# A change to a kernel

A Trainium2 kernel in Tile. Each change is traced through the code before it is run; then its result is given, and at the end why.

## The inputs

From the reference program:

~~~python
D_MODEL = 1024
BATCH = 1
SEQ = 256
DEPTH = 2
MEM_LEN = 256
BLOCK_Q = 128
H_A = 8
DH_A = 64
DC_A = 128
H_IDX = 8
DH_IDX = 64
TOPK_MAX = 256
H_SB = 8
DH_SB = 64
C_CONV = 512
CONV_W = 3
W_A = H_A * DH_A
W_SB = H_SB * DH_SB
W_BRANCH = 512
N_BRANCH = 3
H_X = 4
DH_X = 128
D_FF = 2816
N_BUCKETS = 32
MAX_DISTANCE = 128
DN_ALPHA = (2 * DEPTH) ** 0.25
DN_BETA = (8 * DEPTH) ** -0.25
LN_EPS = 1e-5
N_LN = 4
SPLITS = (W_A, DC_A, H_IDX * DH_IDX, DH_IDX, H_IDX, W_SB, W_SB, W_SB,
          C_CONV, C_CONV, C_CONV, D_MODEL, D_MODEL, D_MODEL)
P_TOTAL = sum(SPLITS)
GRID_W = 64
CTX_LEN = 256
N_EVEN = (DEPTH + 1) // 2
N_ODD = DEPTH // 2
MIX_WIDTH = D_MODEL
DA_HEADS = 4
DA_DK = 64
DA_DV = 2 * DA_DK
MLA_HEADS = 4
MLA_NOPE = 128
MLA_ROPE = 64
MLA_V = 128
MLA_Q_LORA = 256
MLA_KV_LORA = 128
EV_IN = 3 * DA_HEADS * 2 * DA_DK + MLA_Q_LORA + MLA_KV_LORA + MLA_ROPE
NA_HEADS = 16
NA_DH = 64
NA_KH = 8
NA_KW = 16
D_FF_2 = -(-8 * D_MODEL // (3 * 256)) * 256
Q_BLOCK = 128
def setup_inputs(seed=0):
    out = dict(first_inputs(seed))
    for name, value in second_inputs(seed + 1).items():
        if name != "x":
            out[name + "_2"] = value
    return out
def setup_inputs(seed=0):
    import zlib
    import numpy as np
    out = dict(_drawn_inputs(seed))
    spreads = {}
    factors = {'b_gate': 8.0,
     'kv_norm_g': 8.0,
     'rel_bias': 8.0,
     'norm_mix_g_2': 3.995,
     'da_q_g_2': 6.94,
     'da_k_g_2': 8.0,
     'da_lq1_2': 64.0,
     'da_lk1_2': 64.0,
     'da_lq2_2': 8.0,
     'da_lk2_2': 8.0,
     'da_out_g_2': 3.253,
     'mla_q_a_g_2': 8.0,
     'mla_kv_a_g_2': 8.0,
     'mla_q_g_2': 8.0,
     'mla_k_g_2': 8.0,
     'mla_kr_g_2': 8.0,
     'na_q_g_2': 8.0,
     'na_k_g_2': 8.0,
     'na_rpb_2': 6.785}
    for name, (base, spread) in spreads.items():
        noise = np.random.default_rng([zlib.crc32(name.encode()), seed]).standard_normal(out[name].shape)
        drawn = base * np.exp(spread * noise) if base else spread * noise
        out[name] = __import__('jax').numpy.asarray(drawn.astype(out[name].dtype))
    for name, factor in factors.items():
        out[name] = (out[name] * factor).astype(out[name].dtype)
    return out
~~~

## The kernel

This version passes the check below. Parts that the changes do not touch are left out, as marked.

~~~python
import math
from contextlib import ExitStack, nullcontext
import numpy as np
import concourse.bass as bass
import concourse.tile as tile
from concourse import mybir
from concourse._compat import with_exitstack
F32 = mybir.dt.float32
F32R = mybir.dt.float32r
I32 = mybir.dt.int32
AF = mybir.ActivationFunctionType
ALU = mybir.AluOpType
AX = mybir.AxisListType
PSUM = bass.MemoryType.PSUM
DRAM = bass.MemoryType.DRAM
P = 128
D = 1024
KT = D // P
T = 256
NT = T // P
DFF = 2816
FT = DFF // P
DEPTH = 2
ALPHA = float((2 * DEPTH) ** 0.25)
LN_EPS = 1e-5
EPS = 1e-6
NEG = -1e30
NONCAUSAL = -3.0e38
TAKEN = -3.4e38
IDX_SCALE = float(8 ** -0.5 * 64 ** -0.5)
UNIT = 2048
RSQRT_SCALE = 2.0 ** (-13 / 27)
RSQRT_SEED = 1597463007.0 + round(-13 / 27 * 2 ** 23) - 2.0 ** 31
FILL = {
    "vs0": "111", "logits0": "111", "out0": "1", "q0": "111", "cross0": "1111", "crossend0": "3",
    "ffn": "111011101110111", "vs1": "111", "logits1": "111", "out1": "1", "q1": "111", "cross1": "1111",
    "crossend1": "3", "lat": "11111", "latctx": "21111101", "difctx": "11111111", "difx": "11111111",
    "latx": "00000001", "joint": "111", "od0": "1111", "od1": "1111", "od2": "11111111", "odd": "11111111",
}
class Split:
    def __init__(self, net, n):
        self.hs = [net.four(F32R) for _ in range(n // 4)]
        self.ls = [net.four(F32R) for _ in range(n // 4)]
    def h(self, k, c=slice(None)):
        return self.hs[k // 4][:, k % 4, c]
    def l(self, k, c=slice(None)):
        return self.ls[k // 4][:, k % 4, c]
    def put(self, net, i, c, y):
        net.split(self.hs[i][:, :, c], self.ls[i][:, :, c], y)
class Joint:
    def __init__(self, net):
        tile = lambda: net.k4(F32R).rearrange("p (s k t) -> p s k t", s=2, k=2)
        self.hs = [tile() for _ in range(KT // 2)]
        self.ls = [tile() for _ in range(KT // 2)]
    def h(self, k):
        return self.hs[k // 2][:, :, k % 2]
    def l(self, k):
        return self.ls[k // 2][:, :, k % 2]
class Stream:
    def __init__(self, joint, s):
        self.joint = joint
        self.s = s
    def h(self, k, c=slice(None)):
        return self.joint.hs[k // 2][:, self.s, k % 2, c]
    def l(self, k, c=slice(None)):
        return self.joint.ls[k // 2][:, self.s, k % 2, c]
    def put(self, net, i, c, y):
        for j in range(2):
            net.split(self.joint.hs[2 * i + j][:, self.s, :, c], self.joint.ls[2 * i + j][:, self.s, :, c],
                      y[:, 2 * j:2 * j + 2])
class Weights:
    def __init__(self, half, parts):
        self.half = half
        self.parts = parts
    def at(self, o, n):
        i, o = divmod(o, self.half)
        wh, wl = self.parts[i]
        return wh[:, o:o + n], wl[:, o:o + n]
class Net:
    def __init__(self, ctx, tc, I, out):
        self.tc = tc
        self.nc = tc.nc
        self.I = I
        self.out = out
        self.cp = ctx.enter_context(tc.tile_pool(name="cp", bufs=1))
        self.wp = ctx.enter_context(tc.tile_pool(name="wp", bufs=1))
        self.sp = ctx.enter_context(tc.tile_pool(name="sp", bufs=1))
        self.pp = ctx.enter_context(tc.tile_pool(name="pp", bufs=4, space=PSUM))
        self.dp = ctx.enter_context(tc.tile_pool(name="dp", bufs=1, space=DRAM))
        self.n = 0
        self.sides = []
        self.holds = [None]
        self.early = 0
# ... lines 94 to 96 left out
    def t(self, shape, tag, bufs, dt=F32, pool=None):
        self.n += 1
        return (pool or self.sp).tile(shape, dt, tag=tag, name=f"{tag}_{self.n}", bufs=bufs)
    def const(self, shape, name, dt=F32):
        return self.cp.tile(shape, dt, tag=name, name=name, bufs=1)
    def k4(self, dt=F32):
        return self.t([P, 1024], "k4", 20, dt)
    def k2(self, dt=F32):
        return self.t([P, 512], "k2", 7, dt)
    def k1(self, dt=F32):
        return self.t([P, 256], "k1", 6, dt)
    def a2(self, dt=F32):
        return self.t([P, 512], "a2", 8, dt)
    def a1(self, dt=F32):
        return self.t([P, 256], "a1", 4, dt)
    def four(self, dt=F32):
        return self.k4(dt).rearrange("p (k t) -> p k t", k=4)
    def ps(self, tag="pa"):
        self.n += 1
        return self.pp.tile([P, 512], F32, tag=tag, name=f"{tag}_{self.n}", bufs=4)
    def pj(self):
        return self.ps("pj")
    def load(self, dst, src):
        self.nc.sync.dma_start(dst, src)
    def weight(self, src, n, amid=None):
        half = n // 2 if n > UNIT // 2 else n
        parts = []
        for o in range(0, n, half):
            wf = self.t([P, UNIT // 2], "wf", 3, pool=self.wp)[:, :half]
            if not amid:
                self.load(wf, src[:, o:o + half])
            wh = self.t([P, UNIT // 2], "wh", 6, F32R, pool=self.wp)[:, :half]
            wl = self.t([P, UNIT // 2], "wl", 5, F32R, pool=self.wp)[:, :half]
            if len(self.holds) > 1 and self.early == 0:
                self.holds.pop(0)
                self.early = 2
            self.early -= 1
            if amid:
                for i, c in enumerate((slice(0, half // 2), slice(half // 2, half))):
                    self.load(wf[:, c], src[:, o:o + half][:, c])
                    self.split(wh[:, c], wl[:, c], wf[:, c])
                    next(amid, None)
            else:
                with self.after(self.holds[0]):
                    self.split(wh, wl, wf)
            parts.append((wh, wl))
        return Weights(half, parts)
    def side(self, n):
        while n > 0 and self.sides:
            try:
                next(self.sides[0])
                n -= 1
            except StopIteration:
                self.sides.pop(0)
    def skew(self, units, *stages, step=None):
        vals = [None] * len(units)
        for t in range(len(units) + len(stages) - 1):
            for n, stage in enumerate(stages):
                if 0 <= t - n < len(units):
                    vals[t - n] = stage(*units[t - n], vals[t - n])
                if n == 1 and step:
                    step(t)
    def finish(self, gen):
        if gen in self.sides:
            self.sides.remove(gen)
        for _ in gen:
            pass
    def fill(self, place):
        n = self.visits[place] = self.visits.get(place, -1) + 1
        self.side(int(FILL.get(place, "")[n:n + 1] or 0))
    def split(self, h, l, x):
        self.nc.scalar.copy(h, x)
        self.nc.vector.tensor_tensor(l, x, h.bitcast(F32), ALU.subtract)
    def mm3(self, ps, sh, sl, mh, ml, start, stop):
        mm = self.nc.tensor.matmul
        mm(ps, sh, mh, start=start, stop=False)
        mm(ps, sh, ml, start=False, stop=False)
        mm(ps, sl, mh, start=False, stop=stop)
    def colsA(self, ps, w, base, step, xs):
        m = ps.shape[0]
        for k in range(KT):
            wh, wl = w.at(base + k * step, m)
            self.mm3(ps, wh, wl, xs.h(k), xs.l(k), k == 0, k == KT - 1)
    def pair(self, src, xs):
        w = self.weight(src, UNIT)
        ps = self.pj()
        for c in range(2):
            self.colsA(ps[:, c * T:(c + 1) * T], w, c * KT * P, P, xs)
        return ps
    def groupB(self, src, width, streams, major=False, between=None, fill=None):
        todo = [(s, tb) for s in range(len(streams)) for tb in range(NT)]
        w = [self.weight(src[0], 4 * width, between)]
        w.append(self.weight(src[1], 4 * width))
        banks = {}
        for u, (s, tb) in ([(u, x) for x in todo for u in range(2)] if major else
                           [(u, x) for u in range(2) for x in todo]):
            c = slice(tb * P, (tb + 1) * P)
            if u == 0:
                banks[s, tb] = self.pj()
            ps = banks[s, tb]
            for k in range(4):
                j = 4 * u + k
                wh, wl = w[u].at(k * width, width)
                self.mm3(ps[:, :width], streams[s].h(j, c), streams[s].l(j, c), wh, wl, j == 0, j == KT - 1)
            if fill:
                self.fill(fill)
            if u == 1:
                yield s, tb, ps
    def rsqrt(self, v, n):
        V = self.nc.vector
        y = self.t([P, 32], "rq", 6)[:, :n]
        V.tensor_scalar(y.bitcast(I32), v.bitcast(I32), -0.5, RSQRT_SEED, ALU.mult, ALU.add)
        s = RSQRT_SCALE
        if n > 1:
            z = self.t([P, 32], "rq", 6)[:, :n]
            V.tensor_tensor(z, y, v, ALU.mult)
        for i in range(3):
            a = self.t([P, 32], "ra", 2)[:, :n]
            if n == 1:
                V.scalar_tensor_tensor(a, y, v, y, ALU.mult, ALU.mult)
            else:
                V.tensor_tensor(a, y, z, ALU.mult)
            y2 = self.t([P, 32], "rq", 6)[:, :n]
            V.scalar_tensor_tensor(y2, a, 3 * s * s, y, ALU.subtract, ALU.mult)
            if n > 1 and i < 2:
                z2 = self.t([P, 32], "rq", 6)[:, :n]
                V.scalar_tensor_tensor(z2, a, 3 * s * s, z, ALU.subtract, ALU.mult)
                z = z2
            y = y2
            s = 2 * s ** 3
        return y
    def warm(self, func, src):
        self.nc.scalar.activation(self.t([P, 1], "warm", 2), src[:, 0:1], func, scale=0.0)
    def transposes(self, blocks, tag="pa"):
        ps = self.ps(tag)
        for i, b in enumerate(blocks):
            self.nc.tensor.transpose(ps[:, i * P:(i + 1) * P], b, self.ident)
        return ps
    def layer_norm(self, x, tb, acc, scale, gb, eps, xs, after):
        nc = self.nc
        V = nc.vector
        r = x[tb]
        y = x[tb] = self.k4()
        halves = [slice(i * 512, (i + 1) * 512) for i in range(2)]
        rsum = self.t([P, 2], "rsum", 2)
        ss4 = self.t([P, 4], "ss", 2)
        ss, near = ss4[:, :3], ss4[:, 3:]
        for i, s in enumerate(halves):
            with self.after(after):
                V.scalar_tensor_tensor(r[:, s], r[:, s], scale, acc[i], ALU.mult, ALU.add, accum_out=rsum[:, i:i + 1])
            if i == 0:
                V.tensor_scalar(near, rsum[:, 0:1], -2.0 / D, None, ALU.mult)
            nc.scalar.activation(self.k2(), r[:, s], AF.Square, bias=near, accum_out=ss[:, i:i + 1])
        jk = self.t([P, 2], "jc", 2)
        both = self.t([P, 2], "nm", 2)
        nm, far = both[:, 0:1], both[:, 1:2]
        V.tensor_scalar(jk, rsum, -1.0 / D, 0.0, ALU.mult, ALU.add, accum_out=nm)
        V.tensor_tensor(far, nm, near, ALU.subtract)
        V.scalar_tensor_tensor(ss[:, 2:3], far, -float(D), far, ALU.mult, ALU.mult)
        V.scalar_tensor_tensor(y[:, halves[0]], r[:, halves[0]], nm, gb[0][:, halves[0]], ALU.add, ALU.mult)
        jk = self.t([P, 3], "jd", 2)
        ve = self.t([P, 1], "ve", 2)
        V.tensor_scalar(jk, ss, 1.0 / D, eps, ALU.mult, ALU.add, accum_out=ve)
        rs = self.rsqrt(ve, 1)
        c = slice(tb * P, (tb + 1) * P)
        for i, s in enumerate(halves):
            if i == 1:
                V.scalar_tensor_tensor(y[:, s], r[:, s], nm, gb[0][:, s], ALU.add, ALU.mult)
            z = V.scalar_tensor_tensor(y[:, s], y[:, s], rs, gb[1][:, s], ALU.mult, ALU.add)
            if xs is not None:
                ps = self.transposes([y[:, (4 * i + k) * P:(4 * i + k + 1) * P] for k in range(4)])
                xs.put(self, i, c, ps.rearrange("p (k t) -> p k t", k=4))
        return z.ins
    def after(self, ins):
        return nullcontext() if ins is None else self.tc.issue_after(ins)
    def held(self, holds):
        self.holds = [None, *holds]
        self.early = 2
    def load_split(self, src):
        xs = Split(self, KT)
        for i in range(2):
            f = self.four()
            self.load(f, src[:, 4 * i:4 * i + 4])
            self.split(xs.hs[i], xs.ls[i], f)
        return xs
    def ln_params(self, l, i):
        gb = [self.k4() for _ in range(2)]
        for j, nm in enumerate(("ln_g", "ln_b")):
            self.load(gb[j], self.I[nm][l, i:i + 1, :].broadcast_to((P, D)))
        return gb
    def post_ln(self, acc, x, scale, l, i, eps, want_xs=True):
        gb = self.ln_params(l, i)
        xs = Split(self, KT) if want_xs else None
        z, zs = None, []
        for tb in range(NT):
            z = self.layer_norm(x, tb, acc[tb], scale, gb, eps, xs, z)
            zs.append(z)
        self.held(zs)
        return xs
    def ffn_in(self, src, streams, between=None):
        nc = self.nc
        n = len(streams)
        gs = []
        def at(i, u):
            return gs[u][:, :, i] if n == 2 else gs[u // 2][:, 2 * u % 4:2 * u % 4 + 2]
        def more():
            gs.append(self.k4().rearrange("p (j s t) -> p j s t", j=2, s=2) if n == 2 else self.four())
        more()
        for s, tb, ps in self.groupB(src, 512, streams, True, between, None if between else "ffn" if n == 1 else "joint"):
            a = self.k1()
            nc.scalar.activation(a, ps[:, :256], AF.Silu)
            nc.vector.tensor_tensor(a, a, ps[:, 256:], ALU.mult)
            pt = self.transposes([a[:, j * P:(j + 1) * P] for j in range(2)])
            nc.scalar.copy(at(s, 0)[:, :, tb * P:(tb + 1) * P], pt[:, :256].rearrange("p (j t) -> p j t", j=2))
        for j in range(2, FT):
            w = self.weight(src[j], UNIT)
            if between and j > 5 and j % 2 == 0 and self.gen_kv[0] in self.sides:
                self.side(1)
            if not between or j > 9:
                self.mods(n)
            if j % (4 // n) == 0:
                more()
            if n == 2:
                ps, pb = self.pj(), self.ps()
                for c, p in enumerate((ps, pb)):
                    self.colsA(p, w, c * KT * P, P, streams[0].joint)
                a = self.k2()
                nc.scalar.activation(a, ps, AF.Silu)
                nc.vector.tensor_tensor(gs[j // 2][:, j % 2], a.rearrange("p (s t) -> p s t", s=2),
                                        pb.rearrange("p (s t) -> p s t", s=2), ALU.mult)
            else:
                ps = self.pj()
                for c in range(2):
                    self.colsA(ps[:, c * T:(c + 1) * T], w, c * KT * P, P, streams[0])
                a = self.k1()
                nc.scalar.activation(a, ps[:, :T], AF.Silu)
                nc.vector.tensor_tensor(gs[j // 4][:, j % 4], a, ps[:, T:], ALU.mult)
        return at
    def ffn_out(self, src, n, g, amid=iter(()), done=()):
        def part(i, u):
            gh = self.k2(F32R).rearrange("p (k t) -> p k t", k=2)
            gl = self.a2(F32R).rearrange("p (k t) -> p k t", k=2)
            self.split(gh, gl, g(i, u))
            return gh, gl
        return self.projB(src, n, FT, part, amid, done)
    def projB(self, src, n, nk, part, amid=iter(()), done=()):
        accs = [[[self.ps(tag) for _ in range(2)] for _ in range(NT)] for tag in ("pa", "pj")[:n]]
        nu = nk // 2
        tail = [[] for _ in range(n)]
        for u in range(nu):
            w = self.weight(src[u], UNIT)
            now = [part(i, u) for i in range(n)]
            next(amid, None)
            if nk == FT:
                self.mods(n)
            for i in range(n):
                unit = (*now[i], w)
                if u < nu - 2:
                    self.outB(accs[i], [unit], u == 0, False)
                else:
                    tail[i].append(unit)
        for _ in amid:
            pass
        for i in range(n):
            self.outB(accs[i], tail[i], nu == 2, True)
            if done:
                done[i](accs[i])
        return accs
    def outB(self, acc, units, first, last):
        n = 2 * len(units)
        for tb in range(NT):
            c = slice(tb * P, (tb + 1) * P)
            for k, nh in ([(k, nh) for nh in range(2) for k in range(n)] if last else
                          [(k, nh) for k in range(n) for nh in range(2)]):
                yh, yl, w = units[k // 2]
                wh, wl = w.at(k % 2 * D + nh * 512, 512)
                self.mm3(acc[tb][nh], yh[:, k % 2, c], yl[:, k % 2, c], wh, wl, first and k == 0, last and k == n - 1)
    def sidesteps(self, place, n):
        for _ in range(n):
            self.fill(place)
            yield
    def projS(self, src, ys, nk, amid=iter(())):
        def part(i, u):
            o = 2 * u % 4
            return ys[i].hs[u // 2][:, o:o + 2], ys[i].ls[u // 2][:, o:o + 2]
        return self.projB(src, len(ys), nk, part, amid)
    def softmax(self, ps, groups, scale, p):
        nc = self.nc
        V = nc.vector
        n = len(groups)
        mx = self.t([P, 4], "mx", 4)
        sm = self.t([P, 4], "sm", 4)
        for i, (a, b) in enumerate(groups):
            V.reduce_max(mx[:, i:i + 1], ps[:, a:b], axis=AX.X)
        V.tensor_scalar(mx[:, :n], mx[:, :n], -scale, None, ALU.mult)
        for i, (a, b) in enumerate(groups):
            nc.scalar.activation(p[:, a:b], ps[:, a:b], AF.Exp, bias=mx[:, i:i + 1], scale=scale,
                                 accum_out=sm[:, i:i + 1])
        V.reciprocal(sm[:, :n], sm[:, :n])
        return sm
    def scale_groups(self, p, groups, sm):
        for i, (a, b) in enumerate(groups):
            self.nc.vector.tensor_scalar(p[:, a:b], p[:, a:b], sm[:, i:i + 1], None, ALU.mult)
    def constants(self):
        nc = self.nc
        I = self.I
        self.masks = self.t([P, 1152], "masks", 1).rearrange("p (i s) -> p i s", i=3)
        self.load(self.masks, I["c_masks"])
        oh = self.k2()[:32, :384]
        self.load(oh, I["c_onehot"])
        rb = self.t([32, 8], "rb", 1)
        self.load(rb, I["rel_bias"])
        ps = self.ps()
        nc.tensor.matmul(ps[:8, :384], rb, oh, start=True, stop=True)
        wv = self.k2()[:8, :384]
        nc.scalar.copy(wv, ps[:8, :384])
        dr = self.dp.tile([8, 384], F32, name="t5", tag="t5")
        self.load(dr, wv)
        self.t5dram = dr
    def mixer(self, l, xs):
        nc = self.nc
        V = nc.vector
        A = nc.scalar
        I = self.I
        mm = nc.tensor.matmul
        wA = I["mix_A"][l]
        G = [(0, P), (P, 3 * P)]
        vs = self.k4().rearrange("p (t d) -> p t d", t=NT)
        for _, tb, ps in self.groupB(I["mix_vs"][l], 512, [xs], True, fill=f"vs{l}"):
            A.copy(vs[:, tb], ps)
        ps = self.pair(wA[0], xs)
# ... lines 428 to 466 left out
        for hp in range(4):
            banks = self.causal_scores(iqT[:, hp], ikT)
            for i in range(2):
# ... lines 470 to 472 left out
                for tb, (a, e) in enumerate(G):
                    prev = self.masks[:, 0, a:e] if h == 0 else sc[:, a:e]
                    V.scalar_tensor_tensor(sc[:, a:e], re[:, a:e], iw[:, tb, h:h + 1], prev, ALU.mult, ALU.add)
        for a, e in G:
# ... lines 477 to 528 left out
        def gate():
            ps = self.pair(wA[15 + len(gates) // 2], xs)
            for c in range(2):
                n = len(gates)
                if n % 4 == 0:
                    gate.g4 = self.four()
                A.activation(gate.g4[:, n % 4], ps[:, c * T:(c + 1) * T], AF.Sigmoid, bias=bg[:, n % 3, n // 3:n // 3 + 1])
                gates.append(gate.g4[:, n % 4])
        def probabilities(bm):
            p = self.a2()
            sm = self.softmax(bm, G, 1.0, p)
            self.scale_groups(p, G, sm)
            return p
        def queries(kind, hp, _):
            if kind:
                return None
            ql = self.a2().rearrange("p (c t) -> p c t", c=2)
            banks = [self.ps() for _ in range(2)]
            for j in range(2):
                b = slice(64 * j, 64 * j + 64)
                mm(banks[j][:, :T], wuk[b, hp], qaT[b, hp], start=True, stop=True)
            for j in range(2):
                A.mul(ql[:, j], banks[j][:, :T], 0.125)
            return ql
        def weights(kind, hp, ql):
# ... lines 554 to 557 left out
            for i in range(2):
                h = 2 * hp + i
                bm = self.a2()[:, :384]
                nc.gpsimd.tensor_tensor(bm[:, P:384], t5[h // 4][:, h % 4, ::-1], sel[:, P:384], ALU.add)
                nc.gpsimd.tensor_tensor(bm[:, 0:P], t5[h // 4][:, h % 4, P - 1::-1], sel[:, 0:P], ALU.add)
                ps = self.ps()
                mm(ps[:, 0:P], ql[:, i, 0:P], ckT[:, 0:P], start=True, stop=True)
                mm(ps[:, P:384], ql[:, i, P:T], ckT, start=True, stop=True)
                V.tensor_tensor(bm, ps[:, :384], bm, ALU.add)
                out.append(probabilities(bm))
# ... lines 568 to 583 left out
        def turned(kind, hp, ps):
            return [self.causalT(p) for p in ps]
# ... lines 586 to 599 left out
        def heads(kind, hp, ol):
            if kind:
                return
            ps = self.ps()
            for i in range(2):
                mm(ps[64 * i:64 * i + 64, :T], wuv[:, 2 * hp + i], ol[:, i], start=True, stop=True)
            self.split(ys[0].h(hp), ys[0].l(hp), ps[:, :T])
        between = {0: (conv, 0), 1: (conv, 1), 2: (conv, 2), 3: (conv, 3)}
        def aside(t):
            if t in between:
                between[t][0](*between[t][1:])
            elif t > 4:
                gate()
        self.skew([(kind, hp) for kind in range(2) for hp in range(4)], queries, weights, turned, values, heads, step=aside)
        merged = Split(self, KT)
        for j in range(KT):
# ... lines 616 to 620 left out
            for i in range(3):
                dst = ps[:, i * T:(i + 1) * T] if i < 2 else p2[:, :T]
                for k in range(4):
                    wh, wl = w.at((i * 4 + k) * P, P)
                    self.mm3(dst, wh, wl, ys[i].h(k), ys[i].l(k), k == 0, k == 3)
            m = [self.k1() for _ in range(3)]
            for i in range(3):
                V.tensor_tensor(m[i], gates[3 * j + i], ps[:, i * T:(i + 1) * T] if i < 2 else p2[:, :T], ALU.mult)
            V.tensor_tensor(m[0], m[0], m[1], ALU.add)
            V.tensor_tensor(m[0], m[0], m[2], ALU.add)
# ... lines 631 to 635 left out
    def causalT(self, p):
        ps = self.transposes([p[:, i * P:(i + 1) * P] for i in range(3)])
        pT = self.a2()
        self.nc.scalar.copy(pT[:, :384], ps[:, :384])
        return pT
    def causal_scores(self, q, k):
        mm = self.nc.tensor.matmul
        banks = [self.ps() for _ in range(2)]
        for qs, ks, cs in ((slice(0, P), slice(0, P), slice(0, P)), (slice(P, T), slice(0, T), slice(P, 384))):
            for i in range(2):
                b = slice(64 * i, 64 * i + 64)
                mm(banks[i][:, cs], q[b, qs], k[b, ks], start=True, stop=True)
        return banks
    def causal_pv(self, pss, vs, pTs):
        mm = self.nc.tensor.matmul
        for ps, v, pT in zip(pss, vs, pTs):
            mm(ps, v[0], pT[:, 0:T], start=True, stop=False)
        for ps, v, pT in zip(pss, vs, pTs):
            mm(ps[:, P:T], v[1], pT[:, T:384], start=False, stop=True)
    def mem_kv(self, l):
        A = self.nc.scalar
        I = self.I
# ... lines 658 to 668 left out
    def cross(self, l, xs):
        A = self.nc.scalar
        V = self.nc.vector
        I = self.I
        mm = self.nc.tensor.matmul
        qT = self.four()
        for _, tb, ps in self.groupB(I["xa_q"][l], 512, [xs], True, fill=f"q{l}"):
            q = self.k2()
            A.copy(q, ps)
# ... lines 678 to 682 left out
        G = [(0, T), (T, 2 * T)]
        def weights(h, _):
            ps = self.ps("pa" if h % 2 else "pj")
            for tb in range(NT):
                mm(ps[:, tb * T:(tb + 1) * T], qT[:, h, tb * P:(tb + 1) * P], kT[:, h], start=True, stop=True)
            p = self.a2()
            sm = self.softmax(ps, G, float(P ** -0.5), p)
            self.scale_groups(p, G, sm)
            self.fill(f"cross{l}")
            return p
        def turned(h, p):
            ps = self.transposes([p[:, tb * T + kb * P:tb * T + kb * P + P] for kb in range(2) for tb in range(2)])
            pT = self.a2()
            A.copy(pT, ps)
            return pT
        def values(h, pT):
            ps = self.ps()
            for kb in range(2):
                mm(ps[:, :T], v[:, kb, h * P:(h + 1) * P], pT[:, kb * T:(kb + 1) * T], start=kb == 0, stop=kb == 1)
            self.split(o.h(h), o.l(h), ps[:, :T])
# ... lines 703 to 706 left out
    def first_block(self, dbg=None, depth=DEPTH):
        I = self.I
        xs = Split(self, KT)
        f = [self.four() for _ in range(2)]
        def load_x():
            for k, n in ((0, 2), (2, 2), (4, 4)):
                i, c = k // 4, slice(k % 4, k % 4 + n)
                self.load(f[i][:, c], I["xT"][:, k:k + n])
                self.split(xs.hs[i][:, c], xs.ls[i][:, c], f[i][:, c])
                yield
            self.load(self.ident, I["c_ident"])
        self.ident = self.const([P, P], "ident")
        between = load_x()
        next(between)
        self.zero = self.const([P, 1], "zero")
        self.nc.vector.memset(self.zero, 0.0)
        self.kv = {}
        self.gen_kv = [self.mem_kv(l) for l in range(depth)]
        for l in range(depth):
            if l == 0:
                self.sides.insert(0, self.gen_kv[0])
            g = self.ffn_in(I["ffn_w_inA"][l, 0], [xs], between if l == 0 else None)
            if l == 0:
                self.constants()
# ... lines 731 to 742 left out
            g = self.ffn_in(I["ffn_w_inA"][l, 1], [xs])
            (acc,) = self.ffn_out(I["ffn_w_outB"][l, 1], 1, g, self.second_params() if l == DEPTH - 1 else iter(()))
            xs = self.post_ln(acc, x, 2 * ALPHA, l, 3, 4 * LN_EPS, want_xs=l < DEPTH - 1)
            if dbg: dbg(f"x{l}3", x)
        return x
    def conditions(self):
        self.cond = self.const([P, 2, D], "cond")
        self.load(self.cond, self.I["cond"].rearrange("(o s) d -> o s d", o=1).broadcast_to((P, 2, D)))
        self.nc.scalar.activation(self.cond, self.cond, AF.Silu)
    def adaln(self):
        nc = self.nc
        V = nc.vector
        I = self.I
# ... lines 756 to 758 left out
        def fetch():
            if todo:
                l, n = todo.pop(0)
                w = self.t([P, D], "wa", 1, pool=self.wp)
                self.load(w, I["mod_wT"][l, n])
                ws.append((l, n, w))
        fetch()
        yield
        while ws:
            l, n, w = ws.pop(0)
            kind, k = divmod(n, KT)
            if n == 0:
# ... lines 771 to 774 left out
                self.load(ng, I["norm_gT"][l])
            streams = 2 if l == 0 or kind < 2 else 1
            for s in range(streams):
                junk = self.t([P, D], "k2", 7, mybir.dt.bfloat16)
                V.scalar_tensor_tensor(junk, w, 1.0, self.cond[:, s], ALU.mult, ALU.mult, accum_out=mod[:, n, s:s + 1])
                if s == streams - 1:
                    fetch()
                if k < KT - 1 or s < streams - 1:
                    yield
            if k == KT - 1:
# ... lines 785 to 793 left out
    def mods(self, n):
        for _ in range(n):
            next(self.products, None)
    def until(self, thirds):
        while self.kinds < 2 * thirds:
            self.mods(1)
        while self.ended:
            l, kind = self.ended.pop(0)
            n = 2 if l == 0 else 1
            rows = n * KT
            pt = self.pj()
# ... lines 805 to 807 left out
            self.gates[l, kind] = self.dp.tile([rows, P], F32, name=f"gate{l}{kind}", tag=f"gate{l}{kind}")
            self.load(self.gates[l, kind], row)
    def modulated(self, x, mod, kind, s, xs=None):
        gen = self.modulating(x, mod, kind, s, xs)
        while True:
            try:
                next(gen)
            except StopIteration as end:
                return end.value
    def modulating(self, x, mod, kind, s, xs=None, aside=False):
        nc = self.nc
        V = nc.vector
        xs = xs or Split(self, KT)
        zs = []
        for tb in range(NT):
# ... lines 823 to 832 left out
            for i in range(2):
                ps = self.transposes([xn[:, (4 * i + k) * P:(4 * i + k + 1) * P] for k in range(4)], "pj" if aside else "pa")
                y = self.k2().rearrange("p (k t) -> p k t", k=4)
                for k in range(4):
# ... lines 837 to 839 left out
                    if k % 2:
                        V.tensor_scalar(y[:, k], ps[:, k * P:(k + 1) * P], scale, shift, ALU.mult, ALU.add)
                    else:
                        nc.scalar.activation(y[:, k], ps[:, k * P:(k + 1) * P], AF.Identity, bias=shift, scale=scale)
                xs.put(self, i, c, y)
            zs.append(z.ins)
            yield
        if not aside:
            self.held(zs)
        return xs
    def gated(self, x, acc, l, kind, s, out=None):
        V = self.nc.vector
# ... lines 852 to 854 left out
        for tb in range(NT):
            for nh in range(2):
# ... lines 857 to 859 left out
                V.tensor_tensor(x[tb][:, c], x[tb][:, c], t, ALU.add)
                if out is not None:
                    self.load(out[tb * P:(tb + 1) * P, c], x[tb][:, c])
    def rms_scales(self, src, n, w, sq):
        V = self.nc.vector
        self.nc.scalar.activation(sq[:, :n * w], src, AF.Square)
        ss = self.t([P, 8], "ss8", 4)[:, :n]
        V.reduce_sum(ss, sq[:, :n * w].rearrange("p (h d) -> p h d", h=n), axis=AX.X)
        V.tensor_scalar(ss, ss, 1.0 / w, EPS, ALU.mult, ALU.add)
        return self.rsqrt(ss, n)
    def mul_heads(self, dst, src, rs, n, w):
        r3 = rs.rearrange("p (h o) -> p h o", o=1).broadcast_to((P, n, w))
        self.nc.vector.tensor_tensor(dst, src, r3, ALU.mult)
    def rope(self, dst, src, tab, n):
        V = self.nc.vector
# ... lines 875 to 885 left out
    def even_params(self):
        nc = self.nc
        V = nc.vector
        I = self.I
        e = {}
        tab = self.k2()[:, :NT * 128].rearrange("p (t c d) -> p t c d", t=NT, c=2)
        self.load(tab, I["c_rope"])
        gb = self.k2()[:, :256].rearrange("p (n d) -> p n d", n=4)
        for n, src in enumerate((I["da_q_g"], I["da_k_g"], I["mla_q_g"][:, P:], I["mla_kr_g"])):
            self.load(gb[:, n], src.broadcast_to((P, 64)))
        e["krg"] = gb[:, 3]
        e["gT"] = self.t([P, 10], "gT", 1)
        self.load(e["gT"], I["even_gT"])
        la = self.k1().rearrange("p (n d) -> p n d", n=4)
        for n, nm in enumerate(("da_lq1", "da_lk1", "da_lq2", "da_lk2")):
            self.load(la[:, n], I[nm].broadcast_to((P, 64)))
        lp = self.k1()[:, :128].rearrange("p (n d) -> p n d", n=2)
        V.tensor_tensor(lp[:, 0], la[:, 0], la[:, 1], ALU.mult)
        V.tensor_tensor(lp[:, 1], la[:, 2], la[:, 3], ALU.mult)
        ls = self.t([P, 2], "ls", 1)
        V.reduce_sum(ls, lp, axis=AX.X)
        nc.scalar.activation(ls, ls, AF.Exp)
        nl = self.t([P, 1], "nl", 1)
        V.tensor_tensor(nl, ls[:, 1:2], ls[:, 0:1], ALU.subtract)
        lam_init = 0.8 - 0.6 * math.exp(0.0)
        V.tensor_scalar(nl, nl, -lam_init, None, ALU.add)
        e["nl"] = nl
        e["og"] = 1.0 - lam_init
        e["tab"] = []
        for n in range(4):
            full = self.k1().rearrange("p (t c d) -> p t c d", t=NT, c=2)
            e["tab"].append(full)
            for tb in range(NT):
                V.tensor_tensor(full[:, tb, 0], tab[:, tb, 0], gb[:, n], ALU.mult)
                sw = gb[:, n].rearrange("p (a j d) -> p a j d", a=2, j=2)
                o = full[:, tb, 1].rearrange("p (a j d) -> p a j d", a=2, j=2)
                i = tab[:, tb, 1].rearrange("p (a j d) -> p a j d", a=2, j=2)
# ... lines 923 to 930 left out
    def latent_block(self, o, ps, tb, isx, e):
        nc = self.nc
        V = nc.vector
        A = nc.scalar
# ... lines 935 to 947 left out
        if isx:
            kr = self.a1()[:, :64].rearrange("p (h d) -> p h d", h=1)
            V.tensor_scalar(kr[:, 0], ps[:, 384:448], rs[:, 2:3], None, ALU.mult)
            self.rope(nr[:, 0:1], kr, e["tab"][3][:, tb], 1)
        else:
            V.scalar_tensor_tensor(nr[:, 0], ps[:, 384:448], rs[:, 2:3], e["krg"], ALU.mult, ALU.mult)
        V.tensor_copy(nr[:, 1], nr[:, 0])
# ... lines 955 to 974 left out
        for half in range(2):
            ps2 = self.ps()
            mm(ps2, cT[:, 256:384], e["wukv"][:, half * 512:half * 512 + 512], start=True, stop=True)
            p4 = ps2.rearrange("p (h v d) -> p h v d", h=2, v=2)
            A.copy(kc[:, half * 256:half * 256 + 256].rearrange("p (h d) -> p h d", h=2), p4[:, :, 0])
# ... lines 980 to 987 left out
        for half in range(2):
            r3 = rs[:, 2 * half:2 * half + 2].rearrange("p (h o) -> p h o", o=1).broadcast_to((P, 2, 192))
            V.tensor_tensor(qn[half], pq[half][:, :384].rearrange("p (h d) -> p h d", h=2), r3, ALU.mult)
            if isx:
                self.rope(qr[:, 2 * half:2 * half + 2], qn[half][:, :, P:], e["tab"][2][:, tb], 2)
            else:
                V.tensor_copy(qr[:, 2 * half:2 * half + 2], qn[half][:, :, P:])
        pt = self.transposes([qn[h // 2][:, h % 2, :P] for h in range(4)])
# ... lines 996 to 999 left out
        if isx:
            A.copy(o["qrT"][:, :, c], p2)
        else:
            A.activation(o["qrT"][:, :, c], p2, AF.Copy, scale=g[:, 4:5])
        k3 = kc.rearrange("p (h d) -> p h d", h=4)
# ... lines 1005 to 1008 left out
    def even_project(self, streams, e):
        A = self.nc.scalar
        I = self.I
        g = e["gT"]
        lat, raws = [], []
        for s in range(len(streams)):
            lat.append({"krT": self.t([P, 512], "sc", 2).rearrange("p (h t) -> p h t", h=2), "qnT": self.four(), "qrT": self.k2().rearrange("p (c t) -> p c t", c=2),
                        "knT": self.four(), "mv": self.k4().rearrange("p (t h d) -> p t h d", t=NT, h=4)})
            for i in range(2):
                self.nc.gpsimd.memset(lat[s]["krT"][64 - 64 * i:128 - 64 * i, i], 0.0)
        for s, tb, pr in self.groupB(I["ev_lat"], 448, streams, True, fill="lat"):
            raws.append(self.a2())
            A.copy(raws[-1][:, :448], pr[:, :448])
        dif = [{"dv": self.k4().rearrange("p (t d) -> p t d", t=NT)} for _ in streams]
        for s, tb, ps in self.groupB(I["ev_da"][2], 512, streams, True, fill="dv"):
            A.copy(dif[s]["dv"][:, tb], ps)
        def heads(n, nm):
            for o in dif:
                o[nm] = self.four()
            for s, tb, ps in self.groupB(I["ev_da"][n], 512, streams, False, fill=f"da{n}"):
                c = slice(tb * P, (tb + 1) * P)
# ... lines 1030 to 1038 left out
                if s == 1:
                    A.copy(dif[s][nm][:, :, c], p4)
                else:
                    A.activation(dif[s][nm][:, :, c], p4, AF.Copy, scale=g[:, 6 + n:7 + n])
        self.latent_block(lat[1], raws[2], 0, True, e)
        self.latent_block(lat[1], raws[3], 1, True, e)
        heads(0, "dqT")
        self.latent_block(lat[0], raws[0], 0, False, e)
# ... lines 1047 to 1049 left out
    def latent_attend(self, q, kv, y):
        A = self.nc.scalar
        mm = self.nc.tensor.matmul
        nk = len(kv) * T
        nb = nk // P
        po = {}
        def weights(h, tb):
            c = slice(tb * P, (tb + 1) * P)
            ps = self.pj()
            for j, k in enumerate(kv):
                mm(ps[:, j * T:(j + 1) * T], q["qnT"][:, h, c], k["knT"][:, h], start=True, stop=False)
                mm(ps[:, j * T:(j + 1) * T], q["qrT"][:, h // 2, c], k["krT"][:, h % 2], start=False, stop=True)
            p = self.k4()
            self.fill("latctx" if nk == T else "latx")
            sm = self.softmax(ps, [(0, nk)], float(192 ** -0.5), p)
            self.scale_groups(p, [(0, nk)], sm)
            return p
        def values(h, tb, p):
            c = slice(tb * P, (tb + 1) * P)
            if tb == 0:
                po[h] = self.ps()
            pT = p[:, 512:]
            for i in range(nb):
                mm(po[h][:, c], kv[i // 2]["mv"][:, i % 2, h], pT[:, i * P:(i + 1) * P], start=i == 0, stop=i == nb - 1)
            if tb == NT - 1:
                A.copy(y[:, h], po[h][:, :T])
        return [((h, tb), nb, weights, values, None) for h in range(4) for tb in range(NT)]
    def diff_attend(self, q, kv, e, y):
        V = self.nc.vector
        A = self.nc.scalar
        mm = self.nc.tensor.matmul
        nk = len(kv) * T
        nb = nk // P
        po = {}
        def weights(tb, h):
# ... lines 1085 to 1088 left out
            for j, k in enumerate(kv):
                for i in range(2):
                    b = slice(64 * i, 64 * i + 64)
                    mm(banks[i][:, j * T:(j + 1) * T], q["dqT"][b, h, c], k["dkT"][b, h], start=True, stop=True)
            for i in range(2):
                p = both[:, i * 512:i * 512 + nk]
                pe.append((p, self.softmax(banks[i], [(0, nk)], 0.125, p)))
            self.fill("difctx" if nk == T else "difx")
            V.tensor_tensor(pe[1][1][:, 0:1], pe[1][1][:, 0:1], e["nl"], ALU.mult)
            V.tensor_scalar(pe[0][0], pe[0][0], pe[0][1][:, 0:1], None, ALU.mult)
            V.scalar_tensor_tensor(pe[0][0], pe[1][0], pe[1][1][:, 0:1], pe[0][0], ALU.mult, ALU.add)
            return both
        def values(tb, h, a):
            if h == 0:
                po[tb] = self.ps()
            aT = a[:, 512:]
            for i in range(nb):
                mm(po[tb][:, h * P:(h + 1) * P], aT[:, i * P:(i + 1) * P], kv[i // 2]["dv"][:, i % 2, h * P:(h + 1) * P],
                   start=i == 0, stop=i == nb - 1)
        def norm(tb, h):
            if h == 3:
                c = slice(tb * P, (tb + 1) * P)
                on = self.k2().rearrange("p (h d) -> p h d", h=4)
                rs = self.rms_scales(po[tb], 4, P, self.k2())
                self.mul_heads(on, po[tb].rearrange("p (h d) -> p h d", h=4), rs, 4, P)
                pt = self.transposes([on[:, h] for h in range(4)])
                V.tensor_scalar(y[:, :, c], pt.rearrange("p (h t) -> p h t", h=4), e["gT"][:, 8:9], e["og"],
                                ALU.mult, ALU.mult)
        return [((tb, h), nb, weights, values, norm) for tb in range(NT) for h in range(4)]
    def attend(self, units):
        def turned(u, nb, w, v, n, p):
            pt = self.transposes([p[:, i * P:(i + 1) * P] for i in range(nb)])
            self.nc.scalar.copy(p[:, 512:512 + nb * P], pt[:, :nb * P])
            return p
        self.skew(units, lambda u, nb, w, v, n, _: w(*u), lambda u, nb, w, v, n, p: p, turned,
                  lambda u, nb, w, v, n, p: v(*u, p), lambda *_: None, lambda u, nb, w, v, n, _: n and n(*u))
    def odd_project(self, streams, g):
        A = self.nc.scalar
        I = self.I
        out = [{} for _ in streams]
        for n, nm in enumerate(("qT", "kT")):
            ss = streams[:1] if nm == "qT" else streams
            for o in out[:len(ss)]:
                o[nm] = [self.four() for _ in range(2)]
            for u in range(2):
                for s, tb, ps in self.groupB(I["od_w"][2 * n + u], 512, ss, fill=f"od{2 * n + u}"):
# ... lines 1135 to 1138 left out
                    self.mul_heads(q3, q3, self.rms_scales(q, 8, 64, ps), 8, 64)
                    if n == 1 and u == 1 and s == 0 and tb == 0:
                        self.warm(AF.Exp, q)
                    pt = self.transposes([q[:, h * P:(h + 1) * P] for h in range(4)])
                    A.activation(out[s][nm][u][:, :, c], pt.rearrange("p (h t) -> p h t", h=4), AF.Copy, scale=g[:, n:n + 1])
        for o in out:
            o["v"] = [self.k4() for _ in range(NT)]
# ... lines 1146 to 1149 left out
    def odd_attend(self, q, kx, kc):
        nc = self.nc
        V = nc.vector
        A = nc.scalar
# ... lines 1154 to 1160 left out
        def biases(hp):
            for h in (2 * hp, 2 * hp + 1):
                raw = self.k2()[:, :384]
                for rr in range(2):
                    src = bass.AP(tensor=rpb.tensor, offset=rpb.offset + h * 465 + (5 - rr) * 31 - 48,
                                  ap=[[1, 64], [31, 6], [1, 64]])
                    self.load(raw[rr * 64:rr * 64 + 64].rearrange("p (e k) -> p e k", e=6), src)
                bias[h] = self.k2()[:, :384]
                r3 = raw.rearrange("p (e k) -> p e k", e=6)
                nc.gpsimd.tensor_tensor(bias[h].rearrange("p (e k) -> p e k", e=6), r3[:, :, ::-1],
                                        cm.rearrange("p (e k) -> p e k", e=6), ALU.add)
        def weights(hp, tb, _):
            if hp == 0 and tb == 0:
                biases(0)
            c = slice(tb * P, (tb + 1) * P)
            banks = [self.pj() for _ in range(2)]
            for j, k in enumerate(kv):
                for i in range(2):
                    b = slice(64 * i, 64 * i + 64)
                    mm(banks[i][:, j * T:(j + 1) * T], q["qT"][hp // 4][b, hp % 4, c], k["kT"][hp // 4][b, hp % 4],
                       start=True, stop=True)
            e0 = (2 - 2 * tb) * 64
            p = self.k4()
            for i in range(2):
# ... lines 1185 to 1187 left out
                sm = self.softmax(ps, [(0, 512)], 1.0, pi)
                nc.gpsimd.tensor_scalar(pi, pi, sm[:, 0:1], 1.0, ALU.mult, ALU.mult)
            if tb == 0 and hp < 7:
                biases(hp + 1)
            return p
        def turned(hp, tb, p):
            pT = []
            for i in range(2):
                pt = self.transposes([p[:, i * 512 + n * P:i * 512 + (n + 1) * P] for n in range(4)])
                pT.append(self.a2())
                A.copy(pT[i], pt)
            return pT
        def values(hp, tb, pT):
            c = slice(tb * P, (tb + 1) * P)
            if tb == 0:
                po[hp] = self.ps()
            for n in range(4):
                for i in range(2):
                    h = 2 * hp + i
                    mm(po[hp][64 * i:64 * i + 64, c], kv[n // 2]["v"][n % 2][:, h * 64:h * 64 + 64],
                       pT[i][:, n * P:(n + 1) * P], start=n == 0, stop=n == 3)
            if tb == 1:
                self.split(y.h(hp), y.l(hp), po[hp][:, :T])
        self.skew([(hp, tb) for hp in range(8) for tb in range(NT)], weights, lambda hp, tb, p: p, turned, values)
        return y
    def keep(self, name, x):
        kept = self.dp.tile([NT, P, D], F32, name=name, tag=name)
        for tb in range(NT):
            self.load(kept[tb], x[tb])
        return kept
    def back(self, kept):
        x = [self.k4() for _ in range(NT)]
        for tb in range(NT):
            self.load(x[tb], kept[tb])
        return x
    def context(self):
        ctx = [self.k4() for _ in range(NT)]
        for tb in range(NT):
            self.load(ctx[tb], self.I["ctxN"][:, tb])
        return ctx
    def second_params(self):
        self.until(1)
        yield
        e = self.even_params()
        yield
        self.even = e, (yield from self.modulating(self.context(), self.mod[0], 0, 1, aside=True))
    def second_block(self, x, dbg=None):
        I = self.I
# ... lines 1236 to 1243 left out
        def part(i, u):
            yh = self.k2(F32R).rearrange("p (k t) -> p k t", k=2)
            yl = self.a2(F32R).rearrange("p (k t) -> p k t", k=2)
            o = 2 * u % 4
            self.split(yh, yl, ys[i][u // 2][:, o:o + 2])
            return yh, yl
# ... lines 1250 to 1253 left out
        def then(x, s, kind, mod, xs=None):
            def step(acc):
                self.gated(x, acc, 0, kind, s)
                hs[s] = self.modulated(x, mod, kind == 2, s, xs)
            return step
# ... lines 1259 to 1283 left out
def _t5_bucket(n):
    n = np.maximum(n, 0)
    nf = np.maximum(n, 1).astype(np.float32)
    large = 16 + (np.log(nf / np.float32(16)) / np.float32(math.log(8.0)) * np.float32(16)).astype(np.int32)
    return np.where(n < 16, n, np.minimum(large, 31))
def _constants():
# ... lines 1290 to 1294 left out
    def lay(bad, fill):
        tri = np.where(bad, np.float32(fill), np.float32(0))
        return np.concatenate([tri, zero, tri], 1)
# ... lines 1298 to 1310 left out
    c["c_colmask"] = np.tile(np.where(bad, np.float32(NEG), np.float32(0)), (2, 6)).astype(np.float32)
    return c
def _units(w, width):
    k, c = w.shape
    n = max(width // P, 1)
    return (w.reshape(k // P, P, c // width, n, width // n).transpose(2, 1, 3, 0, 4)
            .reshape(c // width, P, k // P * width))
def _gated_units(w):
    w5 = w.reshape(KT, P, 2, FT, P)
    first = w5[:, :, :, :2].reshape(2, 4, P, 512).transpose(0, 2, 1, 3).reshape(2, P, UNIT)
    rest = w5[:, :, :, 2:].transpose(3, 1, 2, 0, 4).reshape(FT - 2, P, UNIT)
    return np.concatenate([first, rest])
def _rows(w, nk):
    k, c = w.shape
    return w.reshape(k // P // nk, nk, P, c).transpose(0, 2, 1, 3).reshape(k // P // nk, P, nk * c)
def _lay(i):
    i = {k: np.asarray(v) for k, v in i.items()}
# ... lines 1328 to 1369 left out
    a["ev_da"] = np.stack([_rows(ca(w[:, n * 512:n * 512 + 512]), 4) for n in range(3)])
    for nm in ("da_q_g", "da_k_g", "mla_q_g", "mla_kr_g", "da_lq1", "da_lk1", "da_lq2", "da_lk2"):
        a[nm] = i[nm + "_2"]
    qg = i["mla_q_g_2"][0]
    a["even_gT"] = ca(np.stack([i["mla_q_a_g_2"][0, :P], i["mla_q_a_g_2"][0, P:], i["mla_kv_a_g_2"][0], qg[:P],
                                np.tile(qg[P:], 2), i["mla_k_g_2"][0], np.tile(i["da_q_g_2"][0], 2),
                                np.tile(i["da_k_g_2"][0], 2), i["da_out_g_2"][0], i["da_out_g_2"][0]], 1))
# ... lines 1377 to 1380 left out
    a["na_gT"] = ca(np.stack([np.tile(i["na_q_g_2"][0], 2), np.tile(i["na_k_g_2"][0], 2)], 1))
# ... lines 1382 to 1384 left out
def tile_two_blocks(ctx: ExitStack, tc: tile.TileContext, args, out):
    net = Net(ctx, tc, args, out)
    net.mod, net.gates = {}, {}
    net.products = net.adaln()
    net.second_block(net.first_block())
def kernel(**inputs):
# ... lines 1391 to 1396 left out
    for name, a in _lay(inputs).items():
        arrays[f"in_{name}_dram"] = a
        args[name] = nc.dram_tensor(f"in_{name}_dram", a.shape, _mybir.dt.from_np(a.dtype), kind="ExternalInput").ap()
    out = nc.dram_tensor("out_0_dram", (T, D), F32, kind="ExternalOutput").ap()
# ... lines 1401 to 1405 left out
~~~

## The check

Each version is built for the chip and then run in the instruction-level simulator with its race detector on. The run must end, and the outputs must be finite and agree with the reference within bounds. A version can fail by a data race, a semaphore race, a deadlock, NaN or inf, wrong values, a read of memory that it has not written, or a refusal by the build. The simulator fills memory that was never written with NaN and refuses most reads of bytes that still belong to an earlier tile. Tile gives a tile its slot at its first write; tiles of one tag take their slots in the order in which the code first writes them, while other ready work may be reordered; a deadlock over slots is found when the kernel is built.

## Change 1, to the kernel above

~~~diff
--- before.py
+++ after.py
@@ -29,8 +29,6 @@
 TAKEN = -3.4e38
 IDX_SCALE = float(8 ** -0.5 * 64 ** -0.5)
 UNIT = 2048
-RSQRT_SCALE = 2.0 ** (-13 / 27)
-RSQRT_SEED = 1597463007.0 + round(-13 / 27 * 2 ** 23) - 2.0 ** 31
 FILL = {
     "vs0": "111", "logits0": "111", "out0": "1", "q0": "111", "cross0": "1111", "crossend0": "3",
     "ffn": "111011101110111", "vs1": "111", "logits1": "111", "out1": "1", "q1": "111", "cross1": "1111",
@@ -204,27 +202,19 @@
                 yield s, tb, ps
     def rsqrt(self, v, n):
         V = self.nc.vector
+        s = 2.0 ** (-1 / 3)
         y = self.t([P, 32], "rq", 6)[:, :n]
-        V.tensor_scalar(y.bitcast(I32), v.bitcast(I32), -0.5, RSQRT_SEED, ALU.mult, ALU.add)
-        s = RSQRT_SCALE
-        if n > 1:
+        V.tensor_scalar(y, v, s ** -2, -0.5, ALU.mult, ALU.mult)
+        a = self.t([P, 32], "ra", 2)[:, :n]
+        if n == 1:
+            V.scalar_tensor_tensor(a, y, v, y, ALU.mult, ALU.mult)
+        else:
             z = self.t([P, 32], "rq", 6)[:, :n]
             V.tensor_tensor(z, y, v, ALU.mult)
-        for i in range(3):
-            a = self.t([P, 32], "ra", 2)[:, :n]
-            if n == 1:
-                V.scalar_tensor_tensor(a, y, v, y, ALU.mult, ALU.mult)
-            else:
-                V.tensor_tensor(a, y, z, ALU.mult)
-            y2 = self.t([P, 32], "rq", 6)[:, :n]
-            V.scalar_tensor_tensor(y2, a, 3 * s * s, y, ALU.subtract, ALU.mult)
-            if n > 1 and i < 2:
-                z2 = self.t([P, 32], "rq", 6)[:, :n]
-                V.scalar_tensor_tensor(z2, a, 3 * s * s, z, ALU.subtract, ALU.mult)
-                z = z2
-            y = y2
-            s = 2 * s ** 3
-        return y
+            V.tensor_tensor(a, y, z, ALU.mult)
+        y2 = self.t([P, 32], "rq", 6)[:, :n]
+        V.scalar_tensor_tensor(y2, a, 3 * s * s, y, ALU.subtract, ALU.mult, reverse0=True)
+        return y2
     def warm(self, func, src):
         self.nc.scalar.activation(self.t([P, 1], "warm", 2), src[:, 0:1], func, scale=0.0)
     def transposes(self, blocks, tag="pa"):
@@ -253,15 +243,14 @@
         V.tensor_scalar(jk, rsum, -1.0 / D, 0.0, ALU.mult, ALU.add, accum_out=nm)
         V.tensor_tensor(far, nm, near, ALU.subtract)
         V.scalar_tensor_tensor(ss[:, 2:3], far, -float(D), far, ALU.mult, ALU.mult)
-        V.scalar_tensor_tensor(y[:, halves[0]], r[:, halves[0]], nm, gb[0][:, halves[0]], ALU.add, ALU.mult)
+        for e, s in zip((V, V), halves):
+            e.scalar_tensor_tensor(y[:, s], r[:, s], nm, gb[0][:, s], ALU.add, ALU.mult)
         jk = self.t([P, 3], "jd", 2)
         ve = self.t([P, 1], "ve", 2)
         V.tensor_scalar(jk, ss, 1.0 / D, eps, ALU.mult, ALU.add, accum_out=ve)
         rs = self.rsqrt(ve, 1)
         c = slice(tb * P, (tb + 1) * P)
         for i, s in enumerate(halves):
-            if i == 1:
-                V.scalar_tensor_tensor(y[:, s], r[:, s], nm, gb[0][:, s], ALU.add, ALU.mult)
             z = V.scalar_tensor_tensor(y[:, s], y[:, s], rs, gb[1][:, s], ALU.mult, ALU.add)
             if xs is not None:
                 ps = self.transposes([y[:, (4 * i + k) * P:(4 * i + k + 1) * P] for k in range(4)])
@@ -312,7 +301,7 @@
             w = self.weight(src[j], UNIT)
             if between and j > 5 and j % 2 == 0 and self.gen_kv[0] in self.sides:
                 self.side(1)
-            if not between or j > 9:
+            if j > (9 if between else 4):
                 self.mods(n)
             if j % (4 // n) == 0:
                 more()
@@ -347,7 +336,7 @@
             w = self.weight(src[u], UNIT)
             now = [part(i, u) for i in range(n)]
             next(amid, None)
-            if nk == FT:
+            if nk == FT and u < nu - 3:
                 self.mods(n)
             for i in range(n):
                 unit = (*now[i], w)
~~~

### Trace

1. The diff, hunk by hunk.
 - Hunk 1 removes the module constants `RSQRT_SCALE` and `RSQRT_SEED`.
 - Hunk 2 rewrites `rsqrt`. It touches tags `rq` (6 slots) and `ra` (2 slots) of `[P, 32]` float32 sliced to `[:, :n]`. Three iterations become one, the seed instruction changes, and `reverse0=True` is added.
 - Hunk 3, in `layer_norm`, moves the centring of half 1 ahead of `jd`/`ve`. It touches the k4 tiles `y` and `r`, plus `nm` and `gb[0]`.
 - Hunk 4, in `ffn_in`, calls `mods(n)` only for j > 4 when `between` is unset, and for j > 9 as before otherwise.
 - Hunk 5, in `projB`, calls `mods(n)` only when `u < nu - 3`.

2. Hunk 1: do any readers of the removed names remain? The printed readers were the two lines in `rsqrt`, and both are removed. The left-out lines cannot be checked, but nothing printed breaks here.

3. Hunk 2, slots. For n = 1, `y`, `a` and `y2` are written in code order, so two `rq` slots and one `ra` slot are used. For n > 1, `y`, `z`, `a` and `y2` use three `rq` and one `ra`. The old code used four `rq` tiles for n = 1 and six for n > 1, so pressure falls. The returned `y2` is written before every caller reads it. All operands are float32 in SBUF starting at partition 0, so the quadrant warning of the Trainium skill's VectorE page does not apply. `reverse0=True` is a new keyword; read as its name says, it gives `(3*s*s - a) * y`. Nothing printed shows the builder refusing it.

4. Hunk 2, the old arithmetic, for comparison. The seed was built from bits as a negative y near -s/sqrt(v). Each trip gave `(a - 3s²)*y` with a near s², which is -2s² times y, and s became 2s³. With s = 2^(-13/27), the sequence is 2^(-4/9), then 2^(-1/3), then 1. Three sign flips from a negative seed end positive at 1/sqrt(v).

5. Hunk 2, the new arithmetic. With s = 2^(-1/3), s⁻² = 1.5874 and 3s² = 1.8899. One correct step needs y near +s/sqrt(v). Then a = s² and (3s² - s²)y = 2s³/sqrt(v) = 1/sqrt(v), so the final line suits such a seed. Does the new first line deliver it? It is `V.tensor_scalar(y, v, s ** -2, -0.5, ALU.mult, ALU.mult)`. Both operations are multiplications, so y = v * 1.5874 * -0.5 = -0.7937 v. No power, division or bit trick appears, and nothing later replaces y. The seed is linear in v and negative.

6. The result in closed form: a = y*v*y = 0.62996 v³, and y2 = (1.8899 - 0.62996 v³)(-0.7937 v) = -1.5 v + 0.5 v⁴. At v = 1 this gives -1, where +1 is wanted. At v = 4 it gives 122, where 0.5 is wanted. At v = 8 it gives 2036, where 0.354 is wanted. The n > 1 branch forms z = y*v and a = y*z, which is the same expression. Every call is therefore wrong, on any schedule.

7. Are the values finite but wrong, or do they overflow? `rsqrt(ve, 1)` multiplies every layer-norm row, and `first_block` runs a chain of them (`N_LN = 4`, `DEPTH = 2`, so eight by the inputs), with each output as the next residual. The last norm of each layer is called with `2 * ALPHA`; the call for the first is not printed. The spread of the input x is left out. If it is near one and the residual dominates, the first norm sees v from about 2 (scale ALPHA) to about 8 (scale 2·ALPHA).

8. Following v = 8: rs = 2036 and r has spread 2.83, so x has spread near 5.8e3 if `ln_g` is near one. The next norm, at scale 1.414, sees v near 6.6e7 and rs = 0.5 v⁴ near 1e31, and x reaches about 8e34. The third norm runs `AF.Square` on values near 1e35. The square, 1e70, exceeds float32's 3.4e38, so `ss` and `ve` are inf. Then y = -inf, a = inf, and `(3s² - a) * y` = (-inf)(-inf) = inf, so rs is inf.

9. From v = 2: rs = -3 + 8 = 5, r has spread 1.41, and x is near 7. The next norm at scale 1.414 sees v near 98 and rs near 4.6e7, giving x near 4.6e8. The one after sees v near 4e17 and rs near 1.3e70, which overflows. Both starting points reach inf within three norms. Inf rows then enter `split`, where `x - h` is inf minus inf, which is NaN.

10. Could the growth fail to start? The map multiplies the spread by rs = 0.5v⁴ - 1.5v. It shrinks only when v is small, below roughly 1.6 or so, and the branch outputs add to v. An input of small spread, with a vanishing `ln_b`, would stay finite and merely wrong. The draw is not printed, so this remains a lesser possibility.

11. Hunk 3: does the moved line read anything unwritten? `y[:, s]` for half 1 needs `r`, `nm` and `gb[0]`, and all three are written above it. `nm` comes from the `accum_out` of the `jk` instruction. `z` still reads `y[:, s]` after it is written. The same tiles are used, and the order closes by data dependence.

12. Hunks 4 and 5: `mods` only pulls `self.products`, and `until` advances it with `while self.kinds < 2 * thirds: self.mods(1)`. For FT = 22, nu = 11, and the calls run for u = 0..7 rather than 0..10. In `ffn_in`, j = 2..4 no longer pulls. `second_params` calls `until(1)` before it reads `self.mod[0]`, so the parts that it reads are finished by then. The `junk` and `wa` tiles are allocated in the same sequence inside the generator, only later. Parts of `adaln` and `second_block` are left out; the printed lines show no tile left unwritten and no slot cycle.

13. Weighing. Hunks 1, 3, 4 and 5 show no fault in the printed lines. The seed line is wrong on every schedule. Its quartic growth through consecutive norms points to overflow to inf and then NaN before any comparison of values. Finite wrong values are the alternative if the inputs are small, and a builder refusal of the new keyword is a distant third. The forecast is non-finite values.

Verdict before the run: it produces NaN or inf (chance of passing: 2 in 100).

### Result

The version produced NaN or inf.

~~~text
NonfiniteError: pa_565_3265 has 20176 nonfinite elements, 41.04817708333333%
~~~

## Trying a fix

Steps 5 to 8 found the linear seed and its overflow. `pa_565_3265` is a `pa` PSUM tile; 20176 at 41.048% implies 49152 elements, 128 by 384, likely mixer data downstream. The seed must be `(v * s ** -2)` to the power -0.5, for both branches.

~~~diff
--- before.py
+++ after.py
@@ -205,5 +205,5 @@
         s = 2.0 ** (-1 / 3)
         y = self.t([P, 32], "rq", 6)[:, :n]
-        V.tensor_scalar(y, v, s ** -2, -0.5, ALU.mult, ALU.mult)
+        V.tensor_scalar(y, v, s ** -2, -0.5, ALU.mult, ALU.pow)
         a = self.t([P, 32], "ra", 2)[:, :n]
         if n == 1:
~~~

The seed becomes s/sqrt(v), so a is s squared and the single step gives 2s³/sqrt(v), which is 1/sqrt(v), positive for every call. Tiles, slots and instruction count stay as they were. The new risk is the power operation itself, which no printed line used, and the delayed `mods` calls, whose effect an early stop may have hidden. The slot order printed shows no cycle, so a pass is likely. Chance of passing: 90 in 100.

The patched version was refused by the build.

~~~text
DOES NOT COMPILE: (TensorScalarPtr: I-2238)Source Kernel "kernel:"File "kernel.py",line 207 [INTERNAL_ERROR] [NCC_IXCG864] ISA check failed
 6# 0x0000562DDD2A659B in bin/walrus_driver
[cut]
~~~

### A second try, on top of the first

The first try had the right cause, but its patch fell short: the build refused it before any value was computed. The message, cut at its end, names `TensorScalarPtr`, instruction I-2238 and line 207 of the kernel. By the diff's numbering that is the patched seed line, the only `tensor_scalar` in `rsqrt`. Its form had built with `ALU.mult` second, so `ALU.pow` set off the ISA check. The single step still needs a positive seed close to s/sqrt(v). A repair has to build it from accepted operations: `AF.Sqrt` on ScalarE with scale `s ** -2` gives sqrt(v)/s, and VectorE's `reciprocal` turns that into s/sqrt(v). One place serves every caller and both branches; restoring the bit seed would also need its extra steps.

~~~diff
--- before.py
+++ after.py
@@ -205,5 +205,6 @@
         s = 2.0 ** (-1 / 3)
         y = self.t([P, 32], "rq", 6)[:, :n]
-        V.tensor_scalar(y, v, s ** -2, -0.5, ALU.mult, ALU.pow)
+        self.nc.scalar.activation(y, v, AF.Sqrt, scale=s ** -2)
+        V.reciprocal(y, y)
         a = self.t([P, 32], "ra", 2)[:, :n]
         if n == 1:
~~~

The table's error in the root, 58 ULP by the Trainium skill's ScalarE page, is squared by the step, so the scales come out close to float32. An in-place `reciprocal` is already used in `softmax`, and no tile is added. The risks are one more activation table, a ScalarE operation inside the norm's chain that shifts the schedule, and any fault of the delayed `mods` calls still hidden. A pass remains likely. Chance of passing: 86 in 100.

The patched version passed the check.

The run confirms that a single step suffices once the seed is s/sqrt(v), and that the delayed `mods` calls and the earlier centring do no harm beside it; the patched version was not run on a chip. The patch cures the fault. It gives up the seed made on VectorE alone: each call now waits for a ScalarE result. The 58 ULP in the second forecast was measured for inputs in [1,2) only. No hunk was tested alone.

## Why change 1 failed

The deciding rule is the code's own arithmetic. With 2s³ = 1, the update `(3s² - a)·y` turns a y near s/sqrt(v) into 1/sqrt(v) and squares its relative error; the closed form with the actual seed must be checked against that. Before the change the bit-pattern seed was near -s/sqrt(v), and three trips with `s = 2 * s ** 3` brought sign and scale to 1/sqrt(v).

The refused try adds a second rule: values that are right on paper do not make an instruction legal. The build's ISA check accepted the `tensor_scalar` seed with two multiplications and refused the same line with `ALU.pow` second.

A chip computing the failing seed would produce the same wrong scales; not run.

The trace in hindsight. Step 5 decided it, with step 6's closed form. One count is false: step 3 says the old code used "six for n > 1" `rq` tiles, but y, z, three y2 and two z2 make seven. Pressure still falls. Step 8 is also false where it says that `ve` and `rs` become inf: it leaves out the third column of `ss`, `-D * far * far`. With values near 1e35 that column overflows to -inf unless the means of the half and of the row all but agree, so the sum in `ve` is inf minus inf, which is NaN, and `rs` is NaN. The forecast of non-finite values stands.

Steps 7 to 9 guessed the input spread, which is unprinted. Their overflow at "the third norm" is likely too late: a 384-column `pa` bank points to the mixer, which in layer 0, going by the order of `FILL`, likely follows the first norm alone. Step 12 rested partly on left-out `adaln` and `second_block` lines; the patched version passed with those hunks in place.

The result settles step 10's doubt (finite but wrong) and step 3's about the new keyword: the build accepted `reverse0=True`. The refusal in the first try concerned `ALU.pow`, which the trace had only noted as absent.

To carry over. When a Newton-style inverse square root loses iterations or changes its seed, substitute the seed line's actual ALU operations into the update and evaluate the closed form at one or two values of v, sign included.
